# A change to a kernel

A Trainium2 kernel in raw Bass. Each change is traced through the code before it is run; then its result is given, and at the end why.

## The inputs

From the reference program:

~~~python
D_MODEL = 2048
BATCH = 1
SEQ = 512
DEPTH = 1
DEC_BATCH = 8
DEC_SEQ = 8
PAST_LEN = 512
PAGE_SIZE = 128
HEAD_DIM = 128
ATTN_HEADS = 8
DIL_GROUPS = ((128, 1), (512, 4), (2048, 16))
N_DIL = len(DIL_GROUPS)
ATTN_WIDTH = ATTN_HEADS * HEAD_DIM
QKV_WIDTH = N_DIL * ATTN_WIDTH
CHUNK = 128
GMLP_GROUPS = 8
GMLP_GROUP_DIM = 128
GMLP_WIDTH = GMLP_GROUPS * GMLP_GROUP_DIM
ROPE_THETA = 10000.0
LN_EPS = 1e-5
DN_ALPHA = float(2 * DEPTH) ** 0.25
DN_BETA = float(8 * DEPTH) ** -0.25
SPLIT_SIZES = (QKV_WIDTH, QKV_WIDTH, QKV_WIDTH, ATTN_WIDTH, GMLP_WIDTH, GMLP_WIDTH, GMLP_WIDTH, D_MODEL, D_MODEL)
SPLIT_POINTS = tuple(int(s) for s in np.cumsum(SPLIT_SIZES)[:-1])
IN_WIDTH = int(sum(SPLIT_SIZES))
kernel_name = "gated_dilated_attn_gmlp_deepnorm_step"
_drawn_inputs = setup_inputs
def setup_inputs(seed: int = 0) -> dict:
    key = jax.random.key(seed)
    ks = jax.random.split(key, 24)
    f32 = jnp.float32
    def nrm(k, shape, scale):
        return jax.random.normal(k, shape, f32) * scale
    inp = {}
    inp['x_prompt'] = nrm(ks[0], (BATCH, SEQ, D_MODEL), 1.0)
    inp['x_sample'] = nrm(ks[1], (DEC_BATCH, DEC_SEQ, D_MODEL), 1.0)
    for g, (win, _) in enumerate(DIL_GROUPS):
        keep = min(win, PAST_LEN)
        shp = (DEPTH, DEC_BATCH, keep, ATTN_HEADS, HEAD_DIM)
        inp['cache_k_w%d' % win] = nrm(ks[2 + 2 * g], shp, 1.0)
        inp['cache_v_w%d' % win] = nrm(ks[3 + 2 * g], shp, 1.0)
    inp['w_in'] = nrm(ks[8], (DEPTH, D_MODEL, IN_WIDTH), D_MODEL ** -0.5)
    inp['b_in'] = nrm(ks[9], (DEPTH, IN_WIDTH), 0.01)
    inp['w_s'] = nrm(ks[10], (DEPTH, GMLP_GROUPS, CHUNK, CHUNK), CHUNK ** -0.5)
    inp['b_s'] = 1.0 + nrm(ks[11], (DEPTH, GMLP_GROUPS, CHUNK), 0.1)
    inp['ln_v_g'] = 1.0 + nrm(ks[12], (DEPTH, GMLP_WIDTH), 0.05)
    inp['ln_v_b'] = nrm(ks[13], (DEPTH, GMLP_WIDTH), 0.02)
    inp['w_o_a'] = nrm(ks[14], (DEPTH, GMLP_WIDTH, D_MODEL), DN_BETA * GMLP_WIDTH ** -0.5)
    inp['w_o_b'] = nrm(ks[15], (DEPTH, ATTN_WIDTH, D_MODEL), DN_BETA * ATTN_WIDTH ** -0.5)
    inp['w_out'] = nrm(ks[16], (DEPTH, D_MODEL, D_MODEL), DN_BETA * D_MODEL ** -0.5)
    inp['ln_g'] = 1.0 + nrm(ks[17], (DEPTH, D_MODEL), 0.05)
    inp['ln_b'] = nrm(ks[18], (DEPTH, D_MODEL), 0.02)
    return inp
def setup_inputs(seed=0):
    import zlib
    import numpy as np
    out = dict(_drawn_inputs(seed))
    spreads = {}
    factors = {'cache_k_w128': 8.0,
     'cache_v_w128': 8.0,
     'cache_k_w512': 8.0,
     'cache_v_w512': 8.0,
     'cache_k_w2048': 8.0,
     'cache_v_w2048': 8.0,
     'b_in': 4.732,
     'b_s': 8.0,
     'ln_v_b': 2.754,
     'w_o_b': 3.869,
     'ln_b': 2.846}
    for name, (base, spread) in spreads.items():
        noise = np.random.default_rng([zlib.crc32(name.encode()), seed]).standard_normal(out[name].shape)
        drawn = base * np.exp(spread * noise) if base else spread * noise
        out[name] = __import__('jax').numpy.asarray(drawn.astype(out[name].dtype))
    for name, factor in factors.items():
        out[name] = (out[name] * factor).astype(out[name].dtype)
    return out
~~~

## The kernel

This version passes the check below. Parts that the changes do not touch are left out, as marked.

~~~python
from contextlib import ExitStack
import numpy as np
import concourse.bass as bass
from concourse import mybir
F32 = mybir.dt.float32
F32R = mybir.dt.float32r
ALU = mybir.AluOpType
ACT = mybir.ActivationFunctionType
P = 128
D = 2048
SEQ = 512
DEC_B = 8
DEC_T = 8
SAMP = DEC_B * DEC_T
TOK = SEQ + SAMP
HALF = TOK // 2
HEADS = 8
GROUPS = 3
KB = D // P
QB = 4
WIDTH = HEADS * P
IN_WIDTH = 136 * P
COL_K, COL_V = GROUPS * WIDTH, 2 * GROUPS * WIDTH
COL_ZB = 3 * GROUPS * WIDTH
COL_U, COL_VA, COL_ZA = COL_ZB + WIDTH, COL_ZB + 2 * WIDTH, COL_ZB + 3 * WIDTH
COL_GA = COL_ZB + 4 * WIDTH
COL_GB = COL_GA + D
PAST = 512
LN_EPS = 1e-5
ALPHA = float(2.0) ** 0.25
SCALE = float(P) ** -0.5
MASKED = -3.0e38
CACHED = 7 * P
NEW = GROUPS * SAMP
CHUNKS = 10
SLOTS = 4 * CHUNKS
LEAD = 3
Q_GATE = 9 * SLOTS
Q_A = Q_GATE + 7 * 8
Q_B = Q_A + 16 * 6
Q_OUT = Q_B + 16 * 6
Q_END = Q_OUT + 16 * 4
R_GATE = 9 * CHUNKS
R_A = R_GATE + 14
R_B = R_A + 16
R_OUT = R_B + 16
def slot_qk(i):
    return 18 + 3 * i
def slot_turn_p(i):
    return 20 + 3 * i
def slot_pv(i):
    return 22 + 3 * i
SLOT_PVS = [32, 33, 34, 35, 36, 36, 37, 37]
def turn_names(attends, kind):
    out = []
    for s in range(SLOTS):
        if attends:
            if s % 2 == 0 and s < 16:
                out += [(s, ("kt", s // 2, 0)), (s, ("kt", s // 2, 1))]
            for i in range(4):
                if s == slot_turn_p(i):
                    out += [(s, ("pt", i, 0)), (s, ("pt", i, 1))]
            if s == 30:
                out += [(s, ("pts", 0)), (s, ("pts", 1))]
        if kind == "head":
            for g in range(GROUPS):
                if s == 12 * g + 11:
                    out += [(s, ("k", g, 0)), (s, ("k", g, 1))]
                if s == 12 * g + 13:
                    out += [(s, ("v", g, 0)), (s, ("v", g, 1))]
        else:
            for j in range(8):
                if s == 4 * j + 5:
                    out += [(s, ("va", j, 0)), (s, ("va", j, 1))]
    return out
TURNS_FIRST = turn_names(False, "head")
TURNS_HEAD = turn_names(True, "head")
TURNS_GMLP = turn_names(True, "gmlp")
def turns_of(f):
    if isinstance(f, int) and f == 0:
        return TURNS_FIRST, 0
    before = len(TURNS_FIRST) + len(TURNS_HEAD) * (f - 1)
    return (TURNS_GMLP if isinstance(f, int) and f == 8 else TURNS_HEAD), before
TURNS_ALL = len(TURNS_FIRST) + 7 * len(TURNS_HEAD) + len(TURNS_GMLP)
SCORES = (["cache", "new", ("qk", 0), ("qk", 1), ("pv", 0), ("qk", 2), ("pv", 1), ("qk", 3),
           ("pv", 2), ("pv", 3), "cached_pv", "sample_out"])
N_SC = len(SCORES)
S_ATT = HEADS * N_SC
SIGNALLED = [n for n in SCORES if n not in ("cache", "cached_pv")]
N_SIG = len(SIGNALLED)
S_SIG = HEADS * N_SIG
CHAIN_FIRST, CHAIN_HEAD = 18, 34
GATE_TABLES = 16 * (5 + 4 + DEC_B)
def build(nc, x_prompt, x_sample, ck, cv, w_in, b_in, w_s, b_s, ln_v_g, ln_v_b, w_o_a, w_o_b,
# ... lines 95 to 97 left out
    yb_d = nc.dram_tensor("yb_scratch", (HEADS, P, TOK), F32, kind="Internal").ap()
    with ExitStack() as ctx:
        sem = lambda name: ctx.enter_context(nc.semaphore(name))
        place = [16512]
        top = 229344
        def sb(name, shape, dt=F32, at=None):
            size = 4 * int(np.prod(shape[1:]))
            if at is None:
                at = place[0]
                place[0] += -(-size // 32) * 32
            assert at + size <= top, (name, at + size)
            return nc.alloc_sbuf_tensor_at(name, list(shape), dt, offset=at)
# ... lines 110 to 125 left out
        pt = sb("pt", [P, 6 * P])
        ss = sb("ss", [SAMP, CACHED + NEW])
        pts = sb("pts", [P, 10, SAMP])
# ... lines 129 to 168 left out
        GQ = GROUPS * TOK
# ... lines 170 to 173 left out
        acc = ctx.enter_context(nc.psum_tensor("acc", [P, 2, 1024], F32))
        turn = ctx.enter_context(nc.psum_tensor("turn", [P, 2, 512], F32))
        scp = ctx.enter_context(nc.psum_tensor("scp", [P, 1024], F32))
# ... lines 177 to 183 left out
        x_loaded, first_in, consts = sem("x_loaded"), sem("first_in"), sem("consts")
# ... lines 185 to 187 left out
        turned, turn_read = sem("turned"), sem("turn_read")
        scored, score_read = sem("scored"), sem("score_read")
        keys_used = sem("keys_used")
# ... lines 191 to 203 left out
        out_turned, out_read = sem("out_turned"), sem("out_read")
# ... lines 205 to 209 left out
        def frame_cols(f, j):
            if isinstance(f, int) and f == 8:
                return COL_VA + j * P if j < 8 else (COL_U if j == 8 else COL_ZA)
            if j == 9:
                return COL_ZB + f * P
            return (0, COL_K, COL_V)[j % 3] + (j // 3) * WIDTH + f * P
        def frames(eng, frame):
            frame(0, 0)
            with eng.Fori(0, 3) as i:
                frame(2 * i + 1, 1)
                frame(2 * i + 2, 0)
            frame(7, 1)
            frame(8, 0)
        def score_no(f, name):
            return N_SC * (f - 1) + SCORES.index(name) + 1
        def signal_no(f, name):
            return N_SIG * (f - 1) + SIGNALLED.index(name) + 1
        @block.sync
        def _(sp):
            def load(q, u, src):
                if not (isinstance(q, int) and q < 4):
                    sp.wait_ge(w_split, q - 3)
                sp.dma_start(raw[:, u % 4, :, :], src).then_inc(w_loaded[u % 4], 16)
            def block_of(w, k, col):
                return w[0, k * P:(k + QB) * P, ds(col, P)].rearrange("(k p) n -> p k n", p=P)
# ... lines 235 to 237 left out
            def frame(f, par):
                for u in range(SLOTS):
                    load(SLOTS * f + u, u, block_of(w_in, QB * (u % 4), frame_cols(f, u // 4)))
# ... lines 241 to 259 left out
        def _(pool):
            pool.dma_start(ident[:], c_id).then_inc(first_in, 16)
            pool.dma_start(bn0[:], b_in[0, 0:P * P].rearrange("(c n) -> c n", n=P)).then_inc(first_in, 16)
            pool.dma_start(bn1[:], b_in[0, P * P:].rearrange("(c n) -> c n", n=P)).then_inc(first_in, 16)
            for dst, src in ((cos, c_cos), (sin, c_sin), (mask, c_mask), (smask, c_smask)):
                pool.dma_start(dst[:], src).then_inc(consts, 16)
            def frame(f, par):
                turns, t0 = turns_of(f)
                names = [n for _, n in turns]
                gmlp = isinstance(f, int) and f == 8
                def store(kind, g):
                    src = knat if kind == "k" else vN[par][g]
                    dst_p, dst_s = (nk_p, nk_s) if kind == "k" else (nv_p, nv_s)
                    stored = k_stored if kind == "k" else v_stored
                    pool.wait_ge(turn_read, t0 + names.index((kind, g, 1)) + 1)
                    if not (isinstance(f, int) and f == 0 and g == 0):
                        pool.wait_ge(stored, 32 * (GROUPS * f + g))
                    keep = dst_p[g].shape[2] // 4
                    pool.dma_start(dst_p[g][0, 0, :, ds(f, 1), :].rearrange("(i r) o d -> i r (o d)", r=4),
                                   src[P - keep:P, 0:4, :]).then_inc(stored, 16)
                    pool.dma_start(dst_s[g][0, :, :, ds(f, 1), :].rearrange("b t o d -> (b t) (o d)"),
                                   src[0:SAMP, 4, :]).then_inc(stored, 16)
                if not gmlp:
                    for g in range(GROUPS):
                        store("k", g)
                        store("v", g)
                else:
                    pool.wait_ge(k_stored, 32 * GROUPS * HEADS)
                    for j in range(8):
                        pool.wait_ge(acc_read, CHUNKS * f + j + 1)
                        if j > 0:
                            pool.wait_ge(turned, t0 + names.index(("va", j - 1, 0)) + 1)
                        pool.tensor_copy(knat[:, 0:4, :].rearrange("p c (r i) -> p c r i", r=4),
                                         stage[:, j % 2, 0:SEQ].rearrange("p (r c i) -> p c r i", r=4, c=4)
                                         ).then_inc(v_sorted, 1)
                if not (isinstance(f, int) and f == 0):
                    a = f - 1
                    pool.wait_ge(y_done, a + 1)
                    pool.dma_start(yb_d[ds(a, 1)].rearrange("o p c -> p (o c)"), yt[:]).then_inc(y_stored, 16)
# ... lines 299 to 311 left out
            pool.wait_ge(g_zero, 1)
            for b in range(DEC_B):
                pool.dma_start(w8n[8 * b:8 * b + 8, :, 8 * b:8 * b + 8],
                               w_s[0, :, 0:8, 0:8].rearrange("g i j -> i g j")).then_inc(g_loaded, 16)
# ... lines 316 to 329 left out
            def residual(n, s):
                pool.dma_start(xn[:, s, 0:4, :], x_res[:, :, ds(n * P, P)]).then_inc(xn_in[s], 16)
                pool.dma_start(xn[0:SAMP, s, 4, :], xs_res[:, ds(n * P, P)]).then_inc(xn_in[s], 16)
            residual(0, 0)
            residual(1, 1)
            with pool.Fori(0, 7) as i:
                for s in range(2):
                    pool.wait_ge(out_read, 4 * i + 2 * s + 2)
                    residual(2 * i + s + 2, s)
            for c in range(5):
                rows = P if c < 4 else SAMP
                dst = (y_prompt[0].rearrange("(i r) d -> r i d", r=4)[c] if c < 4
                       else y_sample.rearrange("b t d -> (b t) d"))
                pool.wait_ge(o_norm, c + 1)
                pool.dma_start(dst, res[0:rows, c, :]).then_inc(o_stored, 16)
        @block.tensor
        def _(pe):
            def quarter(q, u, ks, mh, ml, p, first, last):
                pe.wait_ge(w_split, q + 1)
                for n, k in enumerate(ks):
                    for t, (w, x) in enumerate(((wh, mh), (wh, ml), (wl, mh))):
                        for h in range(2):
                            done = pe.matmul(accv[p][:, h, :], w[:, u % 4, n, :], x[:, k, h * HALF:(h + 1) * HALF],
                                             start=(first and n == 0 and t == 0),
                                             stop=(last and n == QB - 1 and t == 2))
                done.then_inc(w_used, 1)
            def turn_blocks(t0, names, name, pairs):
                n = names.index(name)
                if not (isinstance(t0, int) and t0 + n < 2):
                    pe.wait_ge(turn_read, t0 + n - 1)
                if pairs[0][2:] != (P, P):
                    pe.wait_ge(first_in, 16 * 3)
                bank = n % 2
                for cols, src, rows, width in pairs:
                    done = pe.transpose(turn[0:width, bank, cols:cols + rows], src, ident[0:rows, 0:rows])
                done.then_inc(turned, 1)
            pe.wait_ge(first_in, 16 * 3)
            pe.transpose(turn[:, 0, 0:P], bn0[:], ident[:])
            pe.transpose(turn[:, 0, P:P + 8], bn1[:], ident[0:8, 0:8]).then_inc(b_turned, 1)
            pe.wait_ge(x_loaded, 16 * 5)
            for k in range(KB):
                if k >= 2:
                    pe.wait_ge(x_split, k - 1)
                for r in range(4):
                    pe.transpose(acc[:, k % 2, r * P:(r + 1) * P], xn0[:, r, k * P:(k + 1) * P], ident[:])
                pe.transpose(acc[:, k % 2, SEQ:TOK], xn0[0:SAMP, 4, k * P:(k + 1) * P],
                             ident[0:SAMP, 0:SAMP]).then_inc(x_turned, 1)
            pe.wait_ge(x_split, KB)
            pe.wait_ge(b_ready, 1)
            def frame(f, par):
                turns, t0 = turns_of(f)
                names = [n for _, n in turns]
                attends = not (isinstance(f, int) and f == 0)
                gmlp = isinstance(f, int) and f == 8
                old = 1 - par
                def bank_free(name):
                    if not (isinstance(f, int) and f == 1 and name == "cache"):
                        pe.wait_ge(score_read, score_no(f, name) - 1)
                def keys_turned(b):
                    pe.wait_ge(cache_in[b % 2], 96 * (6 * (f - 1) + b // 2 + 1))
                    for part, tiles in enumerate(((0, 1, 2), (3, 4, 5, 6))):
                        turn_blocks(t0, names, ("kt", b, part),
                                    [(n * P, cache[:, b % 2, t, :], P, P) for n, t in enumerate(tiles)])
                def cache_scores(b):
                    if b == 0:
                        bank_free("cache")
                        pe.wait_ge(q_spread, GROUPS * f)
                    pe.wait_ge(turn_read, t0 + names.index(("kt", b, 1)) + 1)
                    for g, c0, c1, at in ((0, 0, P, 0), (2, P, 3 * P, P), (1, 3 * P, CACHED, 4 * P)):
                        done = pe.matmul(scp[0:SAMP, at:at + c1 - c0], qz[:, g, SAMP * b:SAMP * b + SAMP],
                                         kt[:, c0:c1], start=(b == 0 and g != 2), stop=(b == DEC_B - 1),
                                         skip_group_check=True)
                    done.then_inc(keys_used, 1)
                def new_scores():
                    bank_free("new")
                    for g in range(GROUPS):
                        done = pe.matmul(scp[0:SAMP, g * SAMP:(g + 1) * SAMP], qT[old][g][:, SEQ:TOK],
                                         kT[old][g][:, SEQ:TOK], start=True, stop=True)
                    done.then_inc(scored, 1)
                def prompt_scores(i):
                    bank_free(("qk", i))
                    cols = slice(i * P, (i + 1) * P)
                    pe.matmul(scp[:, 0:SEQ], qT[old][0][:, cols], kT[old][0][:, 0:SEQ], start=True, stop=True)
                    for g in (1, 2):
                        done = pe.matmul(scp[:, SEQ + (g - 1) * P:SEQ + g * P], qT[old][g][:, cols],
                                         kT[old][g][:, cols], start=True, stop=True)
                    done.then_inc(scored, 1)
                def prompt_out(i):
                    bank_free(("pv", i))
                    pe.wait_ge(turn_read, t0 + names.index(("pt", i, 1)) + 1)
                    for n in range(6):
                        g, tile = (0, n) if n < 4 else (n - 3, i)
                        done = pe.matmul(scp[:, 0:P], vN[old][g][:, tile, :], pt[:, n * P:(n + 1) * P],
                                         start=(n == 0), stop=(n == 5))
                    done.then_inc(scored, 1)
                def cached_out(b):
                    if b == 0:
                        bank_free("cached_pv")
                        pe.wait_ge(turn_read, t0 + names.index(("pts", 1)) + 1)
                    slot = b % 4
                    use = 6 * (f - 1) + (4 if b < 4 else 5) + 1 if slot < 2 else 2 * (f - 1) + b // 4 + 1
                    pe.wait_ge(cache_in[slot], 96 * use)
                    for n in range(7):
                        done = pe.matmul(scp[0:DEC_T, b * P:(b + 1) * P], pts[:, n, DEC_T * b:DEC_T * (b + 1)],
                                         cache[:, slot, n, :], start=(n == 0), stop=(n == 6))
                    done.then_inc(pv_used, 1)
                def sample_out():
                    bank_free("sample_out")
                    for g in range(GROUPS):
                        pe.matmul(scp[:, SEQ:SEQ + SAMP], vN[old][g][0:SAMP, 4, :], pts[0:SAMP, 7 + g, :],
                                  start=(g == 0), stop=(g == GROUPS - 1))
                    for b in range(DEC_B):
                        done = pe.transpose(scp[:, DEC_T * b:DEC_T * (b + 1)], osm[:, b * P:(b + 1) * P],
                                            ident[0:DEC_T, 0:DEC_T])
                    done.then_inc(scored, 1)
                for s in range(SLOTS):
                    q = SLOTS * f + s
                    j = s // 4
                    if s % 4 == 0:
                        if not (isinstance(f, int) and f == 0 and j < 2):
                            pe.wait_ge(acc_read, CHUNKS * f + j - 1)
                    quarter(q, s, range(QB * (s % 4), QB * (s % 4) + QB), xh, xl, j % 2, s % 4 == 0, s % 4 == 3)
                    if attends:
                        if s % 2 == 0 and 2 <= s <= 16:
                            cache_scores(s // 2 - 1)
                        if s % 2 == 0 and s < 16:
                            keys_turned(s // 2)
                        if s == 17:
                            new_scores()
                        for i in range(4):
                            if s == slot_qk(i):
                                prompt_scores(i)
                            if s == slot_turn_p(i):
                                pe.wait_ge(normed, 5 * (f - 1) + i + 2)
                                for part in range(2):
                                    turn_blocks(t0, names, ("pt", i, part),
                                                [((n - 4 * part) * P, sc[:, n * P:(n + 1) * P], P, P)
                                                 for n in (range(4) if part == 0 else range(4, 6))])
                            if s == slot_pv(i):
                                prompt_out(i)
                        if s == 30:
                            turn_blocks(t0, names, ("pts", 0),
                                        [(n * SAMP, ss[:, n * P:(n + 1) * P], SAMP, P) for n in range(7)])
                            turn_blocks(t0, names, ("pts", 1),
                                        [(g * SAMP, ss[:, CACHED + g * SAMP:CACHED + (g + 1) * SAMP], SAMP, SAMP)
                                         for g in range(GROUPS)])
                        for b in range(DEC_B):
                            if s == SLOT_PVS[b]:
                                cached_out(b)
                        if s == 38:
                            sample_out()
                    if not gmlp:
                        for g in range(GROUPS):
                            if s == 12 * g + 11:
                                pe.wait_ge(roped, 2 * GROUPS * f + 2 * g + 2)
                                turn_blocks(t0, names, ("k", g, 0),
                                            [(c * P, kT[par][g][:, c * P:(c + 1) * P], P, P) for c in range(4)])
                                turn_blocks(t0, names, ("k", g, 1), [(0, kT[par][g][:, SEQ:TOK], P, SAMP)])
                            if s == 12 * g + 13:
                                pe.wait_ge(acc_read, CHUNKS * f + 3 * g + 3)
                                src = stage[:, (3 * g + 2) % 2, :]
                                turn_blocks(t0, names, ("v", g, 0),
                                            [(c * P, src[:, c * P:(c + 1) * P], P, P) for c in range(4)])
                                turn_blocks(t0, names, ("v", g, 1), [(0, src[:, SEQ:TOK], P, SAMP)])
                    else:
                        for n in range(8):
                            if s == 4 * n + 5:
                                pe.wait_ge(acc_read, CHUNKS * f + n + 1)
                                pe.wait_ge(v_sorted, n + 1)
                                src = stage[:, n % 2, :]
                                turn_blocks(t0, names, ("va", n, 0), [(c * P, knat[:, c, :], P, P) for c in range(4)])
                                turn_blocks(t0, names, ("va", n, 1), [(0, src[:, SEQ:TOK], P, SAMP)])
            frames(pe, frame)
            def mix(g):
                pe.wait_ge(score_read, S_ATT + 3 + g)
                for c in range(4):
                    pe.matmul(scp[:, c * P:(c + 1) * P], vn[:, c, g * P:(g + 1) * P], wct[:, g, :],
                              start=True, stop=True)
                pe.matmul(scp[:, SEQ:SEQ + SAMP], vn[0:SAMP, 4, g * P:(g + 1) * P], w8[:, g, :],
                          start=True, stop=True).then_inc(scored, 1)
            def gate_pair(i, g):
                for s in range(8):
# ... lines 512 to 518 left out
                    if g is None and s >= 6:
                        pe.wait_ge(score_read, S_ATT + s - 6)
                        for n in range(4):
                            done = pe.transpose(scp[:, n * P:(n + 1) * P], wss[:, 4 * (s - 6) + n, :], ident[:])
                        done.then_inc(scored, 1)
                    if i == 1 and s == 0:
                        pe.wait_ge(score_read, S_ATT + 2)
                        for n in range(8):
                            done = pe.transpose(scp[0:SAMP, n * SAMP:(n + 1) * SAMP], w8n[:, n, :],
                                                ident[0:SAMP, 0:SAMP])
                        done.then_inc(scored, 1)
                    if g is not None and s == 6:
                        pe.wait_ge(v_norm, 5)
# ... lines 532 to 542 left out
                            pe.wait_ge(acc_read, R_A)
                            pe.wait_ge(y_split, 8)
                        else:
                            pe.wait_ge(merged, n_merged + 2 * i + half)
                        if first_b and half == 0:
                            pe.wait_ge(yb_split, 8)
                    if v < 4:
                        quarter(q, s, range(QB * v, QB * v + QB), xh, xl, 0, v == 0, v == 3)
                    else:
                        quarter(q, s, range(QB * (v - 4), QB * (v - 4) + QB), yh, yl, 1, v == 4, v == 5)
                    if first_a and s < 2:
                        mix(6 + s)
            branch_pair(0, Q_A, R_A, 0, True, False)
            with pe.Fori(1, 8) as i:
                branch_pair(i, Q_A, R_A, 0, False, False)
            branch_pair(0, Q_B, R_B, 16, False, True)
            with pe.Fori(1, 8) as i:
                branch_pair(i, Q_B, R_B, 16, False, False)
            def out_turn(n, p):
                pe.wait_ge(acc_read, R_OUT + n + 1)
                for part in range(2):
                    if not (isinstance(n, int) and n == 0):
                        pe.wait_ge(out_read, 2 * n + part - 1)
                        if part == 1:
                            pe.wait_ge(first_in, 16 * 3)
                    src = stage[:, p, :]
                    if part == 0:
                        for c in range(4):
                            done = pe.transpose(turn[:, 0, c * P:(c + 1) * P], src[:, c * P:(c + 1) * P], ident[:])
                    else:
                        done = pe.transpose(turn[0:SAMP, 1, 0:P], src[:, SEQ:TOK], ident[:])
                    done.then_inc(out_turned, 1)
            def out_pair(i, first):
                for s in range(8):
                    p = s // 4
                    if s % 4 == 0:
                        if first:
                            pe.wait_ge(acc_read, R_OUT) if p == 0 else pe.wait_ge(merged, 32)
                        else:
                            pe.wait_ge(acc_read, R_OUT + 2 * i + p - 1)
                    if first and p == 0:
                        pe.wait_ge(m_split, QB * (s + 1))
                    quarter(Q_OUT + 8 * i + s, s, range(QB * (s % 4), QB * (s % 4) + QB), xh, xl, p,
                            s % 4 == 0, s % 4 == 3)
                    if s % 4 == 1 and not (first and p == 0):
                        out_turn(2 * i + p - 1, 1 - p)
# ... lines 589 to 593 left out
        def _(act):
            def rounded(c0, u):
                q = 4 * c0 + u
                act.wait_ge(w_loaded[u % 4], 16 * (c0 + u // 4 + 1))
                if not (isinstance(q, int) and q < 4):
                    act.wait_ge(w_used, q - 3)
                nc.scalar.activation(wh[:, u % 4, :, :], raw[:, u % 4, :, :], ACT.Copy).then_inc(w_round, 1)
            def ahead(c0, u):
                rounded(c0, u + LEAD)
            def read_acc(q_end, p, out, func, col):
                act.wait_ge(w_used, q_end)
                nc.scalar.activation(out.rearrange("p (h c) -> p h c", h=2), accv[p], func,
                                     bias=bias[:, ds(col, 1)]).then_inc(acc_read, 1)
# ... lines 607 to 614 left out
            def load_cache(h, src, b, slot):
                dst = cache[:, slot, :, :]
                rows = [c[0, b, :, ds(h, 1), :].rearrange("n o d -> n (o d)") for c in src]
                act.dma_start(dst[:, 0, :], rows[0]).then_inc(cache_in[slot], 16)
                act.dma_start(dst[:, 3:7, :], rows[1].rearrange("(i r) d -> i r d", r=4)).then_inc(cache_in[slot], 16)
                by_class = rows[2].rearrange("(i v u r) d -> v r i u d", v=2, u=2, r=4)
                for r in range(4):
                    act.dma_start(dst[32 * r:32 * r + 32, 1:3, :], by_class[0, r]).then_inc(cache_in[slot], 16)
            def frame(f, par):
# ... lines 624 to 627 left out
                def turn_out(n):
                    name = names[n]
                    bank = n % 2
                    act.wait_ge(turned, t0 + n + 1)
                    if name[0] == "kt":
                        b, part = name[1:]
                        if part == 0 and not (isinstance(f, int) and f == 1 and b == 0):
                            act.wait_ge(keys_used, 8 * (f - 1) + b)
                        out, src = ((kt[:, 0:3 * P], turn[:, bank, 0:3 * P]) if part == 0
                                    else (kt[:, 3 * P:CACHED], turn[:, bank, :]))
                    elif name[0] == "pt":
                        i, part = name[1:]
                        if part == 0 and i > 0:
                            act.wait_ge(scored, signal_no(f, ("pv", i - 1)))
                        out, src = ((pt[:, 0:4 * P], turn[:, bank, :]) if part == 0
                                    else (pt[:, 4 * P:6 * P], turn[:, bank, 0:2 * P]))
# ... lines 644 to 656 left out
                    else:
# ... lines 658 to 661 left out
                        out, src = ((vn[:, 0:4, cols], turn[:, bank, :].rearrange("p (c d) -> p c d", c=4)) if part == 0
                                    else (vn[0:SAMP, 4, cols], turn[0:SAMP, bank, 0:P]))
                    nc.scalar.activation(out, src, ACT.Copy).then_inc(turn_read, 1)
                for s in range(SLOTS):
                    q = SLOTS * f + s
# ... lines 667 to 672 left out
                    if s % 4 == 0 and j >= 0:
                        if not gmlp:
                            if j == 0 and attends:
                                act.wait_ge(turned, t0)
                            if j == 1 and attends:
                                act.wait_ge(roped, 2 * GROUPS * f)
                            if j in (2, 3, 5, 6, 8):
                                act.wait_ge(roped, 2 * GROUPS * f + {2: 1, 3: 2, 5: 3, 6: 4, 8: 5}[j])
                            if j in (4, 7):
                                act.wait_ge(turned, t0 + names.index(("v", j // 3 - 1, 1)) + 1)
                        else:
                            act.wait_ge(turned, t0) if j < 2 else act.wait_ge(turned, t0 + names.index(("va", j - 2, 1)) + 1)
                            if j == 1:
                                act.wait_ge(roped, 2 * GROUPS * HEADS)
# ... lines 687 to 693 left out
                    if attends:
# ... lines 695 to 703 left out
                        if 2 <= (s + 3) // 2 < DEC_B and s % 2 == 1:
                            b = (s + 3) // 2
                            act.wait_ge(turned, t0 + names.index(("kt", b - 2, 1)) + 1)
                            load_cache(f - 1, ck, b, b % 2)
                        if 17 <= s < 21:
                            b = s - 17
                            if b < 2:
                                act.wait_ge(turned, t0 + names.index(("kt", 6 + b, 1)) + 1)
                            else:
                                act.wait_ge(pv_used, 8 * (f - 1))
# ... lines 714 to 724 left out
            def gate_pair(i, g):
                for s in range(8):
                    q = Q_GATE + 8 * i + s
                    ahead(Q_GATE // 4 + 2 * i, s)
                    if s == 0:
                        if g is None:
                            act.wait_ge(turned, TURNS_ALL)
                        else:
                            act.wait_ge(gated, i)
# ... lines 734 to 742 left out
            def y_rounded(g):
                act.wait_ge(y_ready, g + 1)
                nc.scalar.activation(yh[:, ds(g, 1), :], ym[:], ACT.Copy).then_inc(y_round, 1)
# ... lines 746 to 776 left out
            def read_out(n, q_end, p):
                act.wait_ge(w_used, q_end)
                if isinstance(n, int) and n < 2:
                    act.wait_ge(merged, 32)
                else:
                    act.wait_ge(out_turned, 2 * n - 2)
                nc.scalar.activation(stage[:, p, :].rearrange("p (h c) -> p h c", h=2), accv[p],
                                     ACT.Copy).then_inc(acc_read, 1)
# ... lines 785 to 812 left out
        def _(dve):
# ... lines 814 to 816 left out
                def mark(self, ins):
                    self.n += 1
                    ins.then_inc(chain, 1)
                def then(self, ins):
                    self.mark(ins)
                    self.wait()
                def wait(self):
                    dve.wait_ge(chain, self.base + self.n)
            links = Links()
            def split(q, u):
                dve.wait_ge(w_round, q + 1)
                v.tensor_tensor(wl[:, u % 4, :, :], raw[:, u % 4, :, :], wh[:, u % 4, :, :].bitcast(F32),
                                ALU.subtract).then_inc(w_split, 1)
            def ahead(q, u):
                split(q + LEAD, u + LEAD)
            v.memset(qz[:], 0.0).then_inc(zeroed, 1)
            for k in range(KB):
                dve.wait_ge(x_round, k + 1)
                v.tensor_tensor(xl[:, k, :], acc[:, k % 2, 0:TOK], xh[:, k, :].bitcast(F32),
                                ALU.subtract).then_inc(x_split, 1)
            for q in range(LEAD):
                split(q, q)
            dve.wait_ge(consts, 16 * 4)
            dve.wait_ge(zeroed, 1)
            def frame(f, par):
                attends = not (isinstance(f, int) and f == 0)
                gmlp = isinstance(f, int) and f == 8
                links.n = 0
                links.base = 0 if not attends else CHAIN_FIRST + CHAIN_HEAD * (f - 1)
                def rope_rows(j):
                    st = stage[:, j % 2, :]
                    dve.wait_ge(acc_read, CHUNKS * f + j + 1)
                    if not (isinstance(f, int) and f == 0 and j == 0):
                        dve.wait_ge(roped, 2 * GROUPS * f + 2 * (j // 3) + j % 3)
                    links.mark(v.tensor_tensor(rot[0:64, :], st[64:P, :], sin[64:P, :], ALU.mult))
                    links.then(v.tensor_tensor(rot[64:P, :], st[0:64, :], sin[0:64, :], ALU.mult))
                def rope_sum(j):
                    st = stage[:, j % 2, :]
                    dst = (qT if j % 3 == 0 else kT)[par][j // 3]
                    links.then(v.tensor_tensor(dst, st, cos[:], ALU.mult))
                    v.tensor_tensor(dst, dst, rot[:], ALU.add).then_inc(roped, 1)
                def negate(rows, c):
                    v.tensor_scalar(small[0:rows, c:c + 1], small[0:rows, c - 1:c], -1.0, None,
                                    ALU.mult).then_inc(biased, 1)
                def normalise(tile, rows, c):
                    links.then(v.reciprocal(small[0:rows, c + 1:c + 2], small[0:rows, c:c + 1]))
                    v.tensor_scalar(tile, tile, small[0:rows, c + 1:c + 2], None, ALU.mult).then_inc(normed, 1)
                def masked(out, scores, add, top):
                    return v.tensor_tensor_reduce(out, scores, add, SCALE, MASKED, ALU.add, ALU.max, top)
                for s in range(SLOTS):
                    q = SLOTS * f + s
                    ahead(q, s)
                    if attends:
                        if s == 17:
                            dve.wait_ge(keys_used, DEC_B * f)
                            dve.wait_ge(consts, 16 * 4)
                            links.mark(masked(ss[:, 0:3 * P], scp[0:SAMP, 0:3 * P], smask[:, 0:3 * P],
                                              small[0:SAMP, 0:1]))
                            masked(ss[:, 3 * P:CACHED], scp[0:SAMP, SEQ:2 * SEQ], smask[:, 3 * P:CACHED],
                                   small[0:SAMP, 1:2]).then_inc(score_read, 1)
                        if s == 18:
                            dve.wait_ge(scored, signal_no(f, "new"))
                            dve.wait_ge(consts, 16 * 4)
                            masked(ss[:, CACHED:], scp[0:SAMP, 0:NEW], smask[:, CACHED:],
                                   small[0:SAMP, 2:3]).then_inc(score_read, 1)
                            links.wait()
                            dve.wait_ge(score_read, score_no(f, "new"))
                            links.then(v.tensor_reduce(small[0:SAMP, 3:4], small[0:SAMP, 0:3],
                                                       mybir.AxisListType.X, ALU.max))
                            negate(SAMP, 4)
                        if s == 19:
                            dve.wait_ge(expd, 5 * (f - 1) + 1)
                            normalise(ss[:], SAMP, 5)
                        for i in range(4):
                            if s == slot_qk(i) + 1:
                                if i > 0:
                                    dve.wait_ge(turned, turns_of(f)[1] + [n for _, n in turns_of(f)[0]].index(("pt", i - 1, 1)) + 1)
                                dve.wait_ge(scored, signal_no(f, ("qk", i)))
                                dve.wait_ge(consts, 16 * 4)
                                links.mark(masked(sc[:, 0:SEQ], scp[:, 0:SEQ], mask[:, (3 - i) * P:(7 - i) * P],
                                                  small[:, 16:17]))
                                masked(sc[:, SEQ:], scp[:, SEQ:SEQ + 2 * P], mask[:, 7 * P:],
                                       small[:, 17:18]).then_inc(score_read, 1)
                                links.wait()
                                dve.wait_ge(score_read, score_no(f, ("qk", i)))
                                links.then(v.tensor_tensor(small[:, 18:19], small[:, 16:17], small[:, 17:18], ALU.max))
                                negate(P, 19)
                            if s == slot_turn_p(i):
                                dve.wait_ge(expd, 5 * (f - 1) + i + 2)
                                normalise(sc[:], P, 20)
                            if s == slot_pv(i) + 1:
                                if i == 0:
                                    dve.wait_ge(acc_read, CHUNKS * f)
                                    if not (isinstance(f, int) and f == 1):
                                        dve.wait_ge(y_stored, 16 * (f - 1))
                                dve.wait_ge(scored, signal_no(f, ("pv", i)))
                                cols = slice(i * P, (i + 1) * P)
                                v.tensor_tensor(yt[:, cols], scp[:, 0:P], zt[:, cols], ALU.mult).then_inc(score_read, 1)
                        if s == 38:
                            dve.wait_ge(pv_used, 8 * f)
                            v.tensor_copy(osm[:], scp[0:DEC_T, :]).then_inc(score_read, 1)
                        if s == 39:
                            dve.wait_ge(scored, signal_no(f, "sample_out"))
                            links.then(v.tensor_copy(otmp[:], scp[:, SEQ:SEQ + SAMP]))
                            v.tensor_tensor(otmp[:], otmp[:], scp[:, 0:SAMP], ALU.add).then_inc(score_read, 1)
                            dve.wait_ge(score_read, score_no(f, "sample_out"))
                            v.tensor_tensor(yt[:, SEQ:TOK], otmp[:], zt[:, SEQ:TOK], ALU.mult).then_inc(y_done, 1)
                    if not gmlp:
# ... lines 925 to 929 left out
                        if s == 38:
                            dve.wait_ge(roped, 2 * GROUPS * f + 2 * GROUPS)
                            for g in range(GROUPS):
                                dst = qz[:, g, :].rearrange("p (b c) -> p b c", c=SAMP + DEC_T)[:, :, 0:DEC_T]
                                src = qT[par][g][:, SEQ:TOK].rearrange("p (b t) -> p b t", b=DEC_B)
                                v.tensor_copy(dst, src).then_inc(q_spread, 1)
                    elif s >= 35:
                        c = s - 35
                        if c == 0:
                            dve.wait_ge(turn_read, TURNS_ALL)
                            links.then(v.memset(vmv[:], 1.0))
                        rows = P if c < 4 else SAMP
                        for h in range(2):
                            links.then(v.bn_stats(vstat[0:rows, c, h, :], vn[0:rows, c, h * 512:(h + 1) * 512]))
                quota = CHAIN_FIRST if not attends else CHAIN_HEAD
                if not gmlp:
                    assert links.n == quota, (links.n, quota)
            frames(dve, frame)
            def mixed(g):
                dve.wait_ge(scored, S_SIG + 3 + g + 1)
                if not (isinstance(g, int) and g == 0):
                    dve.wait_ge(y_split, g)
# ... lines 952 to 956 left out
                v.tensor_tensor(ym[:, SEQ:TOK].rearrange("p (b t) -> p b t", b=DEC_B),
                                scp[:, SEQ:SEQ + SAMP].rearrange("p (b t) -> p b t", b=DEC_B),
                                bs[:, :, 0:DEC_T].broadcast_to([P, DEC_B, DEC_T]), ALU.add).then_inc(score_read, 1)
                dve.wait_ge(y_mixed, g + 1)
                dve.wait_ge(score_read, S_ATT + 3 + g + 1)
                v.tensor_tensor(ym[:], ym[:], tg[:, ds(g, 1), :], ALU.mult).then_inc(y_ready, 1)
            def y_rest(g):
                dve.wait_ge(y_ready, g + 1)
                dve.wait_ge(y_round, g + 1)
                v.tensor_tensor(yl[:, ds(g, 1), :], ym[:], yh[:, ds(g, 1), :].bitcast(F32),
                                ALU.subtract).then_inc(y_split, 1)
            def normalise_v(c):
                rows = P if c < 4 else SAMP
                t = vn[0:rows, c, :]
                links.then(v.tensor_scalar(t, t, vmv[0:rows, c, 0:1], vmv[0:rows, c, 1:2], ALU.subtract, ALU.mult))
                links.then(v.tensor_tensor(t, t, lnvg[0:rows, :], ALU.mult))
                v.tensor_tensor(t, t, lnvb[0:rows, :], ALU.add).then_inc(v_norm, 1)
            links.base, links.n = links.base + links.n, 0
            for s in range(8):
# ... lines 976 to 992 left out
                if s == 7:
                    dve.wait_ge(scored, S_SIG + 1)
                    v.tensor_tensor(wct[:, 0:4, :], scp[:, 0:SEQ].rearrange("p (g i) -> p g i", g=4),
                                    tri[:].rearrange("p (o i) -> p o i", o=1).broadcast_to([P, 4, P]),
                                    ALU.mult).then_inc(score_read, 1)
            def gate_pair(i, g):
                for s in range(8):
                    ahead(Q_GATE + 8 * i + s, s)
                    if s == 0 and isinstance(g, int):
                        dve.wait_ge(scored, S_SIG + 2)
                        v.tensor_tensor(wct[:, 4:8, :], scp[:, 0:SEQ].rearrange("p (g i) -> p g i", g=4),
                                        tri[:].rearrange("p (o i) -> p o i", o=1).broadcast_to([P, 4, P]),
# ... lines 1005 to 1007 left out
                    if s == 1 and isinstance(g, int):
                        dve.wait_ge(scored, S_SIG + 3)
                        v.tensor_tensor(w8[:], scp[0:SAMP, 0:8 * SAMP].rearrange("p (g i) -> p g i", g=8),
                                        tri8[:].rearrange("p (o i) -> p o i", o=1).broadcast_to([SAMP, 8, SAMP]),
# ... lines 1012 to 1066 left out
            def residual(n, p, uses):
                dve.wait_ge(xn_in[p], 32 * uses)
                for part, (rows, c0, c1) in enumerate(((P, 0, 4), (SAMP, 4, 5))):
                    dve.wait_ge(out_turned, 2 * n + part + 1)
                    v.scalar_tensor_tensor(out=res[0:rows, c0:c1, ds(n * P, P)], in0=xn[0:rows, p, c0:c1, :],
                                           scalar=ALPHA, in1=turn[0:rows, part, 0:(c1 - c0) * P]
                                           .rearrange("p (c d) -> p c d", d=P),
                                           op0=ALU.mult, op1=ALU.add).then_inc(out_read, 1)
            def statistics(n):
                dve.wait_ge(out_read, 2 * n + 2)
                for c in range(5):
                    rows = P if c < 4 else SAMP
                    v.bn_stats(rstat[0:rows, c, ds(n, 1), :], res[0:rows, c, ds(n * P, P)]).then_inc(o_stats, 1)
# ... lines 1080 to 1121 left out
def tables():
    i, r = np.meshgrid(np.arange(P), np.arange(4), indexing="ij")
    prompt = (4 * i + r).T.reshape(-1)
    sample = PAST + np.tile(np.arange(DEC_T), DEC_B)
# ... lines 1126 to 1134 left out
    t = np.tile(np.arange(DEC_T), DEC_B)[:, None]
# ... lines 1136 to 1152 left out
_INS = ["x_prompt", "x_sample", "cache_k_w128", "cache_k_w512", "cache_k_w2048", "cache_v_w128", "cache_v_w512",
        "cache_v_w2048", "w_in", "b_in", "w_s", "b_s", "ln_v_g", "ln_v_b", "w_o_a", "w_o_b", "w_out", "ln_g", "ln_b"]
_KEEPS = (128, 512, 512)
def kernel(**inputs):
# ... lines 1157 to 1160 left out
    def given(name, a):
        arrays[name] = np.ascontiguousarray(a)
        return nc.dram_tensor(name, arrays[name].shape, F32, kind="ExternalInput").ap()
# ... lines 1164 to 1171 left out
    o = {n: nc.dram_tensor("out_" + n, s, F32, kind="ExternalOutput").ap() for n, s in shapes.items()}
# ... lines 1173 to 1180 left out
~~~

## The check

Each version is built for the chip and then run in the instruction-level simulator with its race detector on. The run must end, and the outputs must be finite and agree with the reference within bounds. A version can fail by a data race, a semaphore race, a deadlock, NaN or inf, wrong values, a read of memory that it has not written, or a refusal by the build. The simulator fills memory that was never written with NaN and refuses most reads of bytes that still belong to an earlier tile. The race detector takes semaphore waits and drains, with what follows from them, as order. Queue order serves between TensorE's matmuls and transposes, except in the row-tile case below; on another engine it does not order a compute instruction's write after an earlier compute instruction's read, whatever the distance. It also counts as data races, when nothing orders them, two engines on one PSUM bank and 32-partition quadrant, reads included; two matmuls from different row tiles of one tiling mode into one bank and quadrant; and two Pool instructions in which different Q7 cores both read or both write the same 16 partitions, the cores being counted from each operand's start partition. A wait on an engine's compute instruction covers its earlier compute instructions. Most reads of SBUF or PSUM bytes last written under another tensor's name are refused, padding included.

## Change 1, to the kernel above

~~~diff
--- before.py
+++ after.py
@@ -60,7 +60,7 @@
             for i in range(4):
                 if s == slot_turn_p(i):
                     out += [(s, ("pt", i, 0)), (s, ("pt", i, 1))]
-            if s == 30:
+            if s == slot_pv(3):
                 out += [(s, ("pts", 0)), (s, ("pts", 1))]
         if kind == "head":
             for g in range(GROUPS):
@@ -355,10 +355,8 @@
                 done.then_inc(w_used, 1)
             def turn_blocks(t0, names, name, pairs):
                 n = names.index(name)
-                if not (isinstance(t0, int) and t0 + n < 2):
-                    pe.wait_ge(turn_read, t0 + n - 1)
-                if pairs[0][2:] != (P, P):
-                    pe.wait_ge(first_in, 16 * 3)
+                if n % 2 == 0 and name[0] != "pts" and not (isinstance(t0, int) and t0 + n == 0):
+                    pe.wait_ge(turn_read, t0 + n)
                 bank = n % 2
                 for cols, src, rows, width in pairs:
                     done = pe.transpose(turn[0:width, bank, cols:cols + rows], src, ident[0:rows, 0:rows])
@@ -467,7 +465,7 @@
                                                  for n in (range(4) if part == 0 else range(4, 6))])
                             if s == slot_pv(i):
                                 prompt_out(i)
-                        if s == 30:
+                        if s == slot_pv(3):
                             turn_blocks(t0, names, ("pts", 0),
                                         [(n * SAMP, ss[:, n * P:(n + 1) * P], SAMP, P) for n in range(7)])
                             turn_blocks(t0, names, ("pts", 1),
@@ -561,10 +559,8 @@
             def out_turn(n, p):
                 pe.wait_ge(acc_read, R_OUT + n + 1)
                 for part in range(2):
-                    if not (isinstance(n, int) and n == 0):
-                        pe.wait_ge(out_read, 2 * n + part - 1)
-                        if part == 1:
-                            pe.wait_ge(first_in, 16 * 3)
+                    if part == 0 and not (isinstance(n, int) and n == 0):
+                        pe.wait_ge(out_read, 2 * n)
                     src = stage[:, p, :]
                     if part == 0:
                         for c in range(4):
@@ -841,6 +837,8 @@
             def frame(f, par):
                 attends = not (isinstance(f, int) and f == 0)
                 gmlp = isinstance(f, int) and f == 8
+                turns, t0 = turns_of(f)
+                names = [n for _, n in turns]
                 links.n = 0
                 links.base = 0 if not attends else CHAIN_FIRST + CHAIN_HEAD * (f - 1)
                 def rope_rows(j):
@@ -865,18 +863,23 @@
                     return v.tensor_tensor_reduce(out, scores, add, SCALE, MASKED, ALU.add, ALU.max, top)
                 for s in range(SLOTS):
                     q = SLOTS * f + s
+                    if attends and s == 17:
+                        dve.wait_ge(keys_used, DEC_B * f)
+                    if attends and s == 18:
+                        dve.wait_ge(scored, signal_no(f, "new"))
+                    for i in range(4):
+                        if attends and s == slot_qk(i) + 1:
+                            if i > 0:
+                                dve.wait_ge(turned, t0 + names.index(("pt", i - 1, 1)) + 1)
+                            dve.wait_ge(scored, signal_no(f, ("qk", i)))
                     ahead(q, s)
                     if attends:
                         if s == 17:
-                            dve.wait_ge(keys_used, DEC_B * f)
-                            dve.wait_ge(consts, 16 * 4)
                             links.mark(masked(ss[:, 0:3 * P], scp[0:SAMP, 0:3 * P], smask[:, 0:3 * P],
                                               small[0:SAMP, 0:1]))
                             masked(ss[:, 3 * P:CACHED], scp[0:SAMP, SEQ:2 * SEQ], smask[:, 3 * P:CACHED],
                                    small[0:SAMP, 1:2]).then_inc(score_read, 1)
                         if s == 18:
-                            dve.wait_ge(scored, signal_no(f, "new"))
-                            dve.wait_ge(consts, 16 * 4)
                             masked(ss[:, CACHED:], scp[0:SAMP, 0:NEW], smask[:, CACHED:],
                                    small[0:SAMP, 2:3]).then_inc(score_read, 1)
                             links.wait()
@@ -889,10 +892,6 @@
                             normalise(ss[:], SAMP, 5)
                         for i in range(4):
                             if s == slot_qk(i) + 1:
-                                if i > 0:
-                                    dve.wait_ge(turned, turns_of(f)[1] + [n for _, n in turns_of(f)[0]].index(("pt", i - 1, 1)) + 1)
-                                dve.wait_ge(scored, signal_no(f, ("qk", i)))
-                                dve.wait_ge(consts, 16 * 4)
                                 links.mark(masked(sc[:, 0:SEQ], scp[:, 0:SEQ], mask[:, (3 - i) * P:(7 - i) * P],
                                                   small[:, 16:17]))
                                 masked(sc[:, SEQ:], scp[:, SEQ:SEQ + 2 * P], mask[:, 7 * P:],
~~~

### Trace

1. Hunks, in order.
 - `turn_names`: `pts` moves from slot 30 to `slot_pv(3)` = 22+9 = 31.
 - `turn_blocks`: the `turn_read >= t0+n-1` wait on every turn becomes `turn_read >= t0+n` on even `n` only, and never for `pts`. The `first_in` wait is dropped. PSUM `turn`, two banks.
 - PE slot loop: the `pts` transposes move to slot 31, after `prompt_out(3)`.
 - `out_turn`: `out_read >= 2n+part-1` becomes `out_read >= 2n` for part 0 only; `first_in` goes.
 - DVE `frame`: `turns, t0, names` are added.
 - DVE slot loop: the `keys_used`, `scored` and `turned` waits move above `ahead(q, s)`, and the `consts` waits go.
 - DVE second slot hunk: the old waits are removed at `slot_qk(i)+1`.

2. Does the move to 31 reorder the turns? In a head frame the late turns are pt 3 at 29, `pts`, k 2 at 35 and v 2 at 37. In the gmlp frame `va` falls at `4*j+5`: 5, 9, ..., 25, 29, 33. Nothing else lands at 30 or 31, so both the indices and the list length stay the same. PE and the names list agree, since both emit attends turns before `k`/`va` in a slot. Part of ACT's `turn_out` and the lines that call it are left out, so how it consumes the slot number cannot be read.

3. Is the odd-`n` case still protected? Every name comes as a pair, so part 0 has even `n` and part 1 odd. `t0` does not enter the bank, which is `n % 2`. For pair (n, n+1), the even wait `turn_read >= t0+n` means all turns before n have been read, which includes n-2 and n-1. First trip: `t0=0, n=0` skips, as the old code did for n = 0 and 1. At n=2 in frame 0 the wait is 2. A middle trip, frame 1 kt 1 at n=2: `t0+2`, kt 0 read twice. Ordinary pairs are closed by this wait.

4. Can the stronger even wait hang? At slot 23 pt 1 is followed by k 1, which needs pt 1 part 1 read. ACT's read of pt 1 part 0 waits `scored` for pv 0, issued by PE at slot 22, earlier. kt part 0 on ACT waits `keys_used >= 8(f-1)+b`, given by `cache_scores(b-1)`, which PE runs before `keys_turned(b)` in the same slot. At slot 29 of gmlp, va 6 needs pt 3 read, which needs pv 2 from slot 28. None of the printed waits points forward.

5. `pts` has no wait of its own. What covers it? PE at slot 31 first runs `prompt_out(3)`, with `pe.wait_ge(turn_read, t0 + names.index(("pt", i, 1)) + 1)`. In a head frame f=1, list the indices: kt 0..5 take 0-11 (slots 0-10), k 0 takes 12-13, kt 6 14-15, v 0 16-17, kt 7 18-19, pt 0 20-21, pt 1 22-23, k 1 24-25, v 1 26-27, pt 2 28-29, pt 3 30-31, `pts` 32-33. The wait is `t0+32`: turns 30 and 31 are read, exactly those in the two banks. Head frames are safe.

6. Same question for f=8, the gmlp frame. Slot 29 holds pt 3 and then va 6, because `4*6+5 = 29`. Indices: kt has 16 entries; va 0 to va 5 (slots 5 to 25) have 12; pt 0 to pt 2 have 6. Those 34 take 0-33. Then pt 3 is 34-35, va 6 is 36-37, `pts` is 38-39. `prompt_out(3)` waits `turn_read >= t0+36`. Turns 36 (va 6, bank 0) and 37 (va 6, bank 1) are not covered. `pts` 0 (n=38) then writes bank 0 and `pts` 1 bank 1, while ACT's `nc.scalar.activation(out, src, ACT.Copy).then_inc(turn_read, 1)` for va 6 reads `turn[:, bank, :]`. The old wait was `t0+37` and `t0+38`, which did cover them.

7. Does another wait on PE imply those reads? After issuing va 6, PE meets `w_split` for units 30 and 31, `score_read >= score_no(8, ("pv", 3)) - 1`, and the `turn_read` above.
 - `w_split` for unit 31 comes from DVE slot 28, fed by `w_round` of unit 31.
 - pv 2's `score_read` comes from DVE slot 29, after `ahead`, which waits for the rounding of unit 32 on ACT.
 - That rounding must precede ACT's read of pt 3. Otherwise DVE's slot-29 `normalise`, which sits after `ahead`, would wait on a rounding that waits on the turn of pt 3, which waits on `normed` from that same `normalise`. So rounding 32 comes before pt 3, and va 6 is read after pt 3 since `turn_read` is counted in list order.
 
 No chain reaches va 6. The next wait that covers it is va 7's at slot 33, which comes after `pts`.

8. Does the hazard count? ACT's reads and PE's writes share a bank and quadrants: va 6 part 0 reads all 512 columns on 128 partitions, and `pts` 0 writes 7*64 = 448 columns of the same bank on 128 partitions. The Trainium skill's PSUM page says TensorE writing a bank and quadrant while ScalarE reads it is not arbitrated, raises a collision error and returns wrong data. Only a semaphore orders the two engines, and none is there.

9. `first_in` in `turn_blocks` and `out_turn`: PE already ran `pe.wait_ge(first_in, 16 * 3)` at the top, which covers later PE work. `out_turn`: old part 1 waited `out_read >= 2n`, and part 0 now waits the same value, stronger than 2n-1. For n=1 it is 2, both parts of residual 0. Sound.

10. DVE hoists. Slot 17 waits `keys_used >= 8f` before splitting unit 20; PE's `cache_scores(7)` is at slot 16 and needs only unit 16, split at DVE slot 13. Slot 18 needs PE slot 17. Slots 19, 22, 25 and 28 need PE slots 18, 21, 24 and 27, whose units were split three DVE slots before. Holding back `ahead` starves none of these, so no cycle forms. `consts` is met by DVE's wait for `16 * 4` before the frames.

11. Weighing: frames 0 to 7 look ordered on the printed lines. In frame 8, `pts` overwrites both banks of `turn` with only pt 3 known to be read, while va 6 sits between. No printed wait orders ACT's va 6 reads before the `pts` writes. The expected failure is a data race on PSUM `turn`; if ACT fell far enough behind, va 6 values would also be lost, but the unordered access is met first.

Verdict before the run: it fails with a data race (chance of passing: 5 in 100).

### Result

The version failed with a data race.

~~~text
PsumBankConflict: PSUM bank conflict (core 0): PE WRITE(turn) and the earlier Activation READ(turn) both use PSUM bank 4, partitions 0-31, and nothing orders them: the earlier instruction is Activation instruction #1557 and engine PE is only synchronized with Activation instructions through #1556.
Prior Instruction I-21215 : ACT Activation wait:S[turned]>=315 out=[dt.float32@vn_76_set+768:[[5120, 128], [1024, 4], [1, 128]]] in=[dt.float32@turn_set:[[1024, 128], [1, 512]], 0, 1, 0] func=ActivationFunctionType.Copy  update:S[turn_read]++1
Current Instruction I-11106 :  PE Matmult out=[dt.float32@turn_set:[[1024, 128], [1, 64]]] in=[dt.float32@ident_54_set:[[128, 64], [1, 64]], dt.float32@ss_65_set:[[1088, 64], [1, 128]]] start_tensor_calc=True stop_tensor_calc=True is_transpose=True tile_size=(64, 128) tile_position=(0, 0) 
~~~

## Trying a fix

Steps 6 and 7 found it. For f=8, t0 = 12 + 7*38 = 278, so the ACT read's `turned` >= 315 is index 36, va 6 part 0, bank 0; PE's write from `ss` is `pts` part 0, index 38. Restore the even wait for `pts`; it covers both banks.

~~~diff
--- before.py
+++ after.py
@@ -356,5 +356,5 @@
             def turn_blocks(t0, names, name, pairs):
                 n = names.index(name)
-                if n % 2 == 0 and name[0] != "pts" and not (isinstance(t0, int) and t0 + n == 0):
+                if n % 2 == 0 and not (isinstance(t0, int) and t0 + n == 0):
                     pe.wait_ge(turn_read, t0 + n)
                 bank = n % 2
~~~

In frame 8 `pts` now waits for `turn_read` at t0+38, which covers va 6 in both banks before part 0; part 1 needs nothing more. In frames 1 to 7 the value t0+32 repeats what `prompt_out(3)` awaited. The risk is a hang at slot 31 through left-out ACT lines, but the original already awaited t0+38 at slot 30, before `pts` part 1. A hidden fault after slot 31 of frame 8 is possible, though unlikely. Chance of passing: 94 in 100.

The patched version passed the check.

The run confirms that the restored wait removes the conflict and that nothing hidden follows it; no chip ran the patched version. It cures the fault. It gives up the exemption for `pts`, so in frame 8 PE holds the `pts` transposes until ACT has read `va` 6. In frames 1 to 7 the wait is redundant and could stay dropped. The rest of the change stands, but no run tested its hunks alone.

## Why change 1 failed

The rule that decides the case is that two engines on one PSUM bank and quadrant need an order between them. It is in the message and in the Trainium skill's page on PSUM, which says that simultaneous access is not arbitrated and corrupts reads. Before the change, `pe.wait_ge(turn_read, t0 + n - 1)` gave `pts` its own waits for `t0+37` and `t0+38` in frame 8. By that page, a run on the chip in which the two overlap could raise a collision error and read wrong values (not run).

The trace in hindsight. Step 6 decided the case, and the verdict was right for the right cause.

Step 7 has a false detail: "The next wait that covers it is va 7's at slot 33". `cached_out(0)` at slot 32 already waits for index `("pts", 1)` + 1, that is `t0+40`. It still comes after `pts`, so the finding stands. Steps 2 and 7 leaned on ACT's turn order, whose calling lines are left out; step 2 says so.

The conclusions of steps 9 and 10 (`out_turn`, `first_in`, the hoisted waits) are supported by the patched version, which keeps those edits and passed.

To carry over. When a per-use wait on a shared buffer is dropped because a nearby wait is thought to cover it, list the buffer's use order for every frame kind; an extra use in one kind, here `va` 6 between pt 3 and `pts`, breaks the cover.
